# A change to a kernel

A Trainium2 kernel in Tile for eight cores. Each change is traced through the code before it is run; then its result is given, and at the end why.

## The inputs

From the reference program:

~~~python
D_MODEL = 1024
BATCH = 1
SEQ = 256
DEPTH = 2
N_HEADS = 8
HEAD_DIM = D_MODEL // N_HEADS
ROT_DIM = HEAD_DIM // 4
ROPE_THETA = 500000.0
D_FF = ((8 * D_MODEL // 3 + 255) // 256) * 256
MOBA_BLOCK = 256
MOBA_TOPK = 3
MOBA_Q_CHUNK = 64
SB_Q_BLOCK = 128
N_A_LAYERS = DEPTH // 2
N_B_LAYERS = DEPTH - N_A_LAYERS
DEEPNORM_ALPHA = (2.0 * DEPTH) ** 0.25
DEEPNORM_BETA = (8.0 * DEPTH) ** -0.25
LN_EPS = 1e-5
N_SUB = 3
NEG_INF = -1e30
kernel_name = 'yoco_moba_stickbreak_macaron_deepnorm_adaln'
_drawn_inputs = setup_float32
def setup_float32(seed: int = 0) -> dict:
    key = jax.random.key(0)
    ks = jax.random.split(key, 14)
    d, f = D_MODEL, D_FF
    nrm = jax.random.normal
    return {
        'x': nrm(ks[0], (BATCH, SEQ, d), jnp.float32),
        'c': nrm(ks[1], (BATCH, d), jnp.float32),
        'w_ada': nrm(ks[2], (DEPTH, d, 3 * N_SUB * d), jnp.float32) * (0.1 * d ** -0.5),
        'b_ada': nrm(ks[3], (DEPTH, 3 * N_SUB * d), jnp.float32) * 0.01,
        'ln_g': 1.0 + 0.02 * nrm(ks[4], (DEPTH, N_SUB, d), jnp.float32),
        'ln_b': 0.02 * nrm(ks[5], (DEPTH, N_SUB, d), jnp.float32),
        'w_ffn_in': nrm(ks[6], (DEPTH, 2, d, 2 * f), jnp.float32) * d ** -0.5,
        'w_ffn_out': nrm(ks[7], (DEPTH, 2, f, d), jnp.float32) * (f ** -0.5 * DEEPNORM_BETA),
        'w_qkv_a': nrm(ks[8], (N_A_LAYERS, d, 3 * d), jnp.float32) * d ** -0.5,
        'w_q_b': nrm(ks[9], (N_B_LAYERS, d, d), jnp.float32) * d ** -0.5,
        'w_kv_ada': nrm(ks[10], (d, 2 * d), jnp.float32) * (0.1 * d ** -0.5),
        'b_kv_ada': nrm(ks[11], (2 * d,), jnp.float32) * 0.01,
        'w_kv_b': nrm(ks[12], (d, 2 * d), jnp.float32) * d ** -0.5,
        'w_o': nrm(ks[13], (DEPTH, d, d), jnp.float32) * (d ** -0.5 * DEEPNORM_BETA),
    }
def setup_float32(seed=0):
    import zlib
    import numpy as np
    out = dict(_drawn_inputs(seed))
    spreads = {}
    factors = {'b_ada': 8.0, 'b_kv_ada': 8.0}
    for name, (base, spread) in spreads.items():
        noise = np.random.default_rng([zlib.crc32(name.encode()), seed]).standard_normal(out[name].shape)
        drawn = base * np.exp(spread * noise) if base else spread * noise
        out[name] = __import__('jax').numpy.asarray(drawn.astype(out[name].dtype))
    for name, factor in factors.items():
        out[name] = (out[name] * factor).astype(out[name].dtype)
    return out
def setup_inputs():
    return {k: jnp.asarray(v).astype(jnp.bfloat16) for k, v in setup_float32(0).items()}
~~~

## The kernel

This version passes the check below. Parts that the changes do not touch are left out, as marked.

~~~python
import numpy as np
import ml_dtypes
import concourse.bass as bass
import concourse.tile as tile
from concourse import mybir
BF = mybir.dt.bfloat16
F32 = mybir.dt.float32
I32 = mybir.dt.int32
ACT = mybir.ActivationFunctionType
ALU = mybir.AluOpType
AX = mybir.AxisListType
D = 1024
FF = 2816
FS = FF // 8
# ... lines 15 to 19 left out
def input_shard_spec():
    return {
        "c": (None, C8),
        "w_ada": (None, C8, None),
        "w_ffn_out": (None, None, C8, None),
        "w_q_b": (None, None, C8),
        "w_kv_ada": (C8, None),
        "w_o": (None, C8, None),
    }
def _tables():
    half = 16
    inv = np.power(500000.0, -np.arange(half, dtype=np.float64) * 2.0 / 32)
    ang = (np.arange(256, dtype=np.float32)[:, None] * inv.astype(np.float32)[None, :]).astype(np.float64)
    cos, sin = np.cos(ang), np.sin(ang)
    f = np.zeros((128, 384), np.float32)
    f[:, 0:128] = np.eye(128)
# ... lines 36 to 43 left out
    q = np.arange(128)[:, None]
    k = np.arange(128)[None, :]
    b = np.zeros((128, 384), np.float32)
    b[:, 0:128] = np.eye(128)
    b[:, 128:256] = np.where(k <= q, 0.0, -1e30)
    b[:, 256:384] = np.where(k < q, 0.0, -1e30)
    oh = np.zeros((8, 128, 8), np.float32)
# ... lines 51 to 53 left out
class Plan:
    def __init__(self):
# ... lines 56 to 58 left out
        self.cur = None
        self.gap = 0.0
    def add(self, gen, at=None, prio=0.0):
        st = [gen, self.cur[1] if at is None and self.cur else (at or 0.0), None, prio]
        st[2] = next(gen, None)
        if st[2] is not None:
            self.streams.append(st)
    def mark(self, name):
        self.marks[name] = self.cur[1]
    def run(self):
        while self.streams:
            best = None
            for st in self.streams:
                req = st[2]
                while isinstance(req, str) and req in self.marks:
                    st[1] = max(st[1], self.marks[req])
                    self.cur = st
                    req = st[2] = next(st[0], None)
                if req is None or isinstance(req, str):
                    continue
                start = max(st[1], self.free.get(req[0], 0.0))
                key = start + st[3]
                if best is None or key < best[0]:
                    best = (key, start, st)
            self.streams = [st for st in self.streams if st[2] is not None]
            if best is None:
                assert not self.streams, "streams wait for marks that are never set"
                return
            _, start, st = best
            eng, dur, lat = st[2]
            self.gap = start - self.free.get(eng, 0.0)
# ... lines 90 to 92 left out
    def emit(self, st, start):
        self.cur = st
        st[2] = next(st[0], None)
def kernel(tc, ins, outs):
    nc = tc.nc
    G8 = [list(range(8))]
# ... lines 99 to 102 left out
    pid = nc.sync.partition_id()
    x, out = ins["x"], outs[0]
    with (
        tc.sbuf_pool(name="const", bufs=1) as cp,
        tc.sbuf_pool(name="recv", bufs=1) as rp,
# ... lines 108 to 113 left out
    ):
# ... lines 115 to 118 left out
        ada0 = cp.tile([128, 11264], BF, name="ada0", tag="ada")
        adaA = ada0[:, 0:2048]
        xin = cp.tile([128, 2, 1024], BF, name="xin")
# ... lines 122 to 124 left out
        vec2 = cp.tile([96, 128], BF, name="vec2")
        win = [cp.tile([128, 8, 2, FS], BF, name=f"win{i}", tag=f"win{i}") for i in range(3)]
        wout = [cp.tile([128, 3, 1024], BF, name=f"wout{i}", tag=f"wout{i}") for i in range(3)]
        wqkv = cp.tile([128, 8, 3, 128], BF, name="wqkv")
# ... lines 129 to 187 stand in the diff
        nc.vector.memset(onesf[:], 1.0)
        cols = cp.tile([128, 2], BF, name="cols")
        nc.vector.memset(cols[:, 0:1], 1.0)
        nc.vector.memset(cols[:, 1:2], 1024.0)
        steps = cp.tile([128, 2], F32, name="steps")
        nc.vector.memset(steps[:, 0:1], 0.0)
        nc.vector.memset(steps[:, 1:2], D * D * EPS / 8)
        yrecv = [[rp.tile([128, 8, 128], BF, name=f"yr{n}_{h}") for h in range(2)] for n in range(2)] * 3
# ... lines 196 to 204 stand in the diff
                cc.remote_dma_broadcast_einops(dst[:], src, remote_sem=s, repeat="R p f -> S p R f")
                cc.wait_inc(s, 16, acquire=[dst[:]])
            def a2a(dst, src):
                s = next(sems)
                cc.remote_dma_broadcast_einops(dst[:], src, remote_sem=s, rearrange="R p S f -> S p R f")
                cc.wait_inc(s, 16, acquire=[dst[:]])
            plan = Plan()
            PE, VE, SE, PL = "pe", "ve", "se", "pl"
            L = 0.15
            junk_mm = cp.tile([128, 512], BF, name="junk_mm")
            nc.gpsimd.memset(junk_mm[:], 0.0)
            def fill(dst, n):
# ... lines 217 to 223 stand in the diff
            cond = cp.tile([128, 1], BF, name="cond")
            mod0 = cp.tile([128, 72], F32, name="mod0")
            mod1 = cp.tile([128, 88], F32, name="mod1")
            vT = [cp.tile([128, n], F32, name=f"vT{i}") for i, n in enumerate((72, 88, 96))]
            lng, lnb = vT[2][:, 0:48], vT[2][:, 48:96]
            vT1x = cp.tile([128, 88], F32, name="vT1x")
# ... lines 230 to 232 left out
            def ada_mm(pieces, i):
                nb = sum(n for _, n in pieces)
                pa = pbg.tile([128, nb], F32, name="pa", tag="bg")
                o = 0
                for t, n in pieces:
                    for b in range(n):
                        nc.tensor.matmul(pa[:, o : o + 1], t[:, b * 128 : (b + 1) * 128], cond[:], start=True, stop=True)
                        o += 1
                return pa, nb
            def ada_send(pa, nb, i):
                sa = cp.tile([128, nb], F32, name=f"sa{i}")
                nc.vector.tensor_copy(sa[:], pa[:])
                gather(mrecv[i], sa[:])
            def ada_sum(dst, i):
                nc.vector.tensor_reduce(dst, mrecv[i][:].rearrange("p r b -> p b r"), axis=AX.X, op=ALU.add)
            def vec_T(i, t, n):
                pt = pbg.tile([128, n], BF, name="pvt", tag="bg")
                nc.tensor.transpose(pt[:], t[:], ctab[0:n, 0:n])
                return pt
            nc.scalar.activation(ct[:], cvec[:], ACT.Tanh, scale=0.5)
            nc.vector.tensor_scalar(ct[:], ct[:], 1.0, 0.5, op0=ALU.add, op1=ALU.mult)
            nc.vector.tensor_tensor(cond[:], ct[:], cvec[:], op=ALU.mult)
            pw = pmm.tile([128, 512], F32, name="pw", tag="mm")
            fill(pw[:], 4)
            pa, nb = ada_mm([(adaA, 16)], 0)
            ada_send(pa, nb, 0)
            pt = vec_T(0, vec0, 72)
            nc.vector.tensor_copy(vT[0][:], pt[:])
            xT = [cp.tile([128, 8, 128], BF, name=f"xT{h}") for h in range(2)]
            for h in range(2):
                pt = pmm.tile([128, 8, 128], BF, name="pxt", tag="mm")
# ... lines 264 to 270 stand in the diff
            for h in range(2):
                for k in range(8):
                    if k % 2 == 0:
                        nc.vector.tensor_scalar(
                            h0[h][:, k, :], xT[h][:, k, :], mod0[:, 8 + k : 9 + k], mod0[:, k : k + 1], op0=ALU.mult, op1=ALU.add
                        )
                    elif k in (1, 5, 7):
                        nc.scalar.activation(
                            h0[h][:, k, :], xT[h][:, k, :], ACT.Identity, bias=mod0[:, k : k + 1], scale=mod0[:, 8 + k : 9 + k]
                        )
                    else:
                        nc.gpsimd.tensor_scalar(
                            h0[h][:, k, :], xT[h][:, k, :], mod0[:, 8 + k : 9 + k], mod0[:, k : k + 1], op0=ALU.mult, op1=ALU.add
                        )
            plan.free = {PE: 9.5, VE: 10.5, SE: 10.5, PL: 5.0}
            def pick(src, r):
                junk = wp.tile([128, 8], F32, name="junk")
                nc.vector.scalar_tensor_tensor(junk[:], src, 1.0, oh[:], op0=ALU.mult, op1=ALU.mult, accum_out=r)
# ... lines 289 to 294 stand in the diff
            def vec(name):
                return cp.tile([128, 1], F32, name=name)
            def norm_mod(tag, ln, shift, scale):
                g = cp.tile([128, 8], F32, name=f"G{tag}")
                bb = cp.tile([128, 8], F32, name=f"B{tag}")
                gb = cp.tile([128, 8, 2], BF, name=f"GB{tag}")
                nc.vector.scalar_tensor_tensor(g[:], scale, 1.0, lng[:, ln * 8 : ln * 8 + 8], op0=ALU.add, op1=ALU.mult)
                nc.vector.scalar_tensor_tensor(bb[:], scale, 1.0, lnb[:, ln * 8 : ln * 8 + 8], op0=ALU.add, op1=ALU.mult)
                Go[tag] = vec(f"Go{tag}")
                GB[tag] = gb
                yield VE, 0.2, L
                pick(g[:], Go[tag][:])
                nc.vector.tensor_add(bb[:], bb[:], shift)
                nc.vector.tensor_scalar_mul(gb[:, :, 0], g[:], -1.0 / D)
                nc.vector.tensor_scalar_mul(gb[:, :, 1], bb[:], 1.0 / (16 * D))
            def prep(n):
# ... lines 311 to 315 left out
                nc.vector.tensor_scalar(gt[:], modv(gl, gj), 1.0, w, op0=ALU.add, op1=ALU.mult)
                if n < 6:
                    l, j = (0, 3 * n) if n < 3 else (1, 3 * (n - 3))
                    yield from norm_mod(n, m, modv(l, j), modv(l, j + 1))
                gate[m] = vec(f"gate{m}")
                pick(gt[:], gate[m][:])
                if n < 6:
# ... lines 323 to 326 left out
                    yield VE, 0.3, L
                    nc.vector.tensor_mul(gG[m][:], gate[m][:], Go[n][:])
                    nc.vector.tensor_scalar_mul(ga[:], ga[:], ALPHA)
                    nc.vector.tensor_scalar_mul(ba[:], ba[:], ALPHA)
                    lnab[n] = (ga, ba)
                plan.mark(f"prep{n}")
            def col_fix(tag, pieces):
                tot = sum(p[0].shape[-1] for p in pieces)
                r = cp.tile([2, tot], BF, name=f"cf{tag}")
                o = 0
                for p in pieces:
                    n = p[0].shape[-1]
                    yield PE, 8 * n / 2400 + 0.03, L
                    pc = pbg.tile([2, n], F32, name="pc", tag="bg")
                    for k in range(8):
                        nc.tensor.matmul(pc[:], GB[tag][:, k, :], p[k], start=k == 0, stop=k == 7)
                    yield SE, 0.4, L
                    nc.scalar.copy(r[:, o : o + n], pc[:])
                    o += n
                fix[tag] = r
                plan.mark(f"fix{tag}")
            def rsqrt(v):
                y = wp.tile([128, 1], I32, name="rq_y", bufs=4)
                yield VE, 0.07, L
                nc.vector.tensor_scalar(y[:], v[:].bitcast(I32), -0.5, MAGIC, op0=ALU.mult, op1=ALU.add)
# ... lines 352 to 354 left out
                nc.vector.scalar_tensor_tensor(a[:], y0, y0, v[:], op0=ALU.mult, op1=ALU.mult)
                b = wp.tile([128, 1], F32, name="rq_b", bufs=4)
                yield VE, 0.07, L
                nc.vector.scalar_tensor_tensor(b[:], a[:], 10 / 3, a[:], op0=ALU.subtract, op1=ALU.mult)
                r = wp.tile([128, 1], F32, name="rq_r", bufs=4)
                yield VE, 0.07, L
                nc.vector.scalar_tensor_tensor(r[:], b[:], 5.0, y0, op0=ALU.add, op1=ALU.mult)
                return r[:]
            def stats(n, h):
                s = wp.tile([128, 2], F32, name="st_s", bufs=3)
                yield VE, 0.25, L
                nc.vector.tensor_reduce(s[:], srecv[n - 1][h][:].rearrange("p r f -> p f r"), axis=AX.X, op=ALU.add)
                v = wp.tile([128, 1], F32, name="st_v", bufs=3)
                ms = wp.tile([128, 2], BF, name="st_ms", bufs=3)
                nc.vector.scalar_tensor_tensor(v[:], s[:, 0:1], s[:, 0:1], s[:, 1:2], op0=ALU.mult, op1=ALU.subtract, reverse1=True)
                nc.vector.tensor_copy(ms[:, 0:1], s[:, 0:1])
                yc = yield from rsqrt(v)
                sc = cp.tile([128, 4], F32, name=f"sc{n}_{h}")
                yield VE, 0.45, L
                nc.vector.scalar_tensor_tensor(ms[:, 1:2], v[:], 6.0, yc, op0=ALU.mult, op1=ALU.mult)
                nc.vector.tensor_scalar_mul(sc[:, 0:1], yc, D * 3 / 16)
                nc.vector.scalar_tensor_tensor(sc[:, 1:2], yc, D * D * 9 / 128, yc, op0=ALU.mult, op1=ALU.mult)
                nc.vector.tensor_scalar_mul(sc[:, 2:3], yc, D * 3 / 8)
                nc.vector.scalar_tensor_tensor(sc[:, 3:4], yc, 3 / 8, s[:, 0:1], op0=ALU.mult, op1=ALU.mult)
                yield PE, 0.06, L
                pm = ptr.tile([2, 128], BF, name="pm", tag="tr")
                nc.tensor.transpose(pm[:], ms[:], ident)
                mr = cp.tile([2, 128], BF, name=f"mr{n}_{h}")
                yield VE, 0.13, L
                nc.vector.tensor_copy(mr[:], pm[:])
                sc_all[n, h], mr_all[n, h] = sc, mr
                plan.mark(f"st{n}_{h}")
            def next_res(n, h):
                sc = sc_all[n, h]
                dg = wp.tile([128, 2, 128], F32, name="dg")
                yield SE, 0.6, L
                nc.scalar.activation(dg[:, 0, :], identf, ACT.Copy, scale=sc[:, 2:3])
                nc.scalar.activation(dg[:, 1, :], identf, ACT.Copy, scale=sc[:, 3:4])
                yield PE, 0.45, L
# ... lines 394 to 401 left out
                yield SE, 0.3, L
                nc.scalar.activation(t[:], a[:], ACT.Identity, scale=lnab[n][0][:], bias=lnab[n][1][:])
                t_all[n, h] = t
                if n < 5:
                    yield f"prep{n + 1}"
                    yield SE, 0.3, L
                    tg = wp.tile([128, 128], F32, name="tg", bufs=3)
                    nc.scalar.activation(tg[:], t[:], ACT.Copy, scale=Go[n + 1][:])
                    tg_all[n, h] = tg
                plan.mark(f"t{n}_{h}")
            def evac(n, h, po, scale):
                ys = wp.tile([128, 8, 128], BF, name="ysend", bufs=3)
# ... lines 414 to 430 stand in the diff
                yield VE, 0.26, L
                nc.vector.scalar_tensor_tensor(z[:], pz[:, 0:128], gate[n][:], t_all[n, h][:], op0=ALU.mult, op1=ALU.add)
                zz = wp.tile([128, 2, 128], BF, name="zz")
                yield SE, 0.4, L
                nc.scalar.copy(zz[:, 0, :], z[:])
                nc.scalar.activation(zz[:, 1, :], z[:], ACT.Square)
                yield PE, 0.06, L
                for j in range(2):
# ... lines 439 to 447 stand in the diff
                yield from next_res(n + 1, h)
            def send_k(h, z):
                zk = wp.tile([128, 128], BF, name="zk")
                yield SE, 0.3, L
                nc.scalar.activation(zk[:], z[:], ACT.Copy, scale=Go["k"][:])
                yield PL, 0.05, 2.2
                gather(krecv[h], zk[:])
                plan.mark(f"zk{h}")
            def finish(n, h):
                yield f"t{n}_{h}"
                yield f"prep{n + 1}"
                yield PE, 0.45, L
                pz = psm.tile([128, 130], F32, name="pz", tag="sm")
                fill_gap(pz[:, 0:128], 0.06)
                for r in range(8):
                    nc.tensor.matmul(pz[:, 0:128], yrecv[n][h][:, r, :], ident, start=r == 0, stop=r == 7)
                zg = wp.tile([128, 128], BF, name="zg")
# ... lines 465 to 471 stand in the diff
                pg = pmm.tile([128, FS], F32, name="pg", tag="mm")
                pu = pmm.tile([128, FS], F32, name="pu", tag="mm")
                fill_gap(pg[:], 0.2)
                for k in range(4):
                    nc.tensor.matmul(pg[:], src[:, k, :], wi[:, k, 0, :], start=k == 0, stop=False)
                    nc.tensor.matmul(pu[:], src[:, k, :], wi[:, k, 1, :], start=k == 0, stop=False)
                yield PE, 1.18, 0.0
                for k in range(4, 8):
                    nc.tensor.matmul(pg[:], src[:, k, :], wi[:, k, 0, :], start=False, stop=n == 0 and k == 7)
                    nc.tensor.matmul(pu[:], src[:, k, :], wi[:, k, 1, :], start=False, stop=n == 0 and k == 7)
                hr = r2 = 0.5
                if n > 0:
                    yield f"fix{n}"
                    yield f"st{n}_{h}"
                    hr, r2 = sc_all[n, h][:, 0:1], sc_all[n, h][:, 1:2]
                    yield PE, 0.3, L
                    nc.tensor.matmul(pg[:], mr_all[n, h][:], fix[n][:, 0:FS], start=False, stop=True)
                    nc.tensor.matmul(pu[:], mr_all[n, h][:], fix[n][:, FS : 2 * FS], start=False, stop=True)
                th = wp.tile([128, FS], F32, name="th")
                yield SE, 0.35, L
                nc.scalar.activation(th[:], pg[:], ACT.Tanh, scale=hr)
                q1 = wp.tile([128, FS], F32, name="q1")
                yield VE, 0.44, L
                nc.vector.scalar_tensor_tensor(q1[:], th[:], 1.0, pg[:], op0=ALU.add, op1=ALU.mult)
                act = wp.tile([128, FS], BF, name="act")
                yield VE, 0.44, L
                nc.vector.scalar_tensor_tensor(act[:], pu[:], r2, q1[:], op0=ALU.mult, op1=ALU.mult)
                yield PE, 0.16, L
                pt = ptr.tile([128, 3, 128], BF, name="pat", tag="tr")
                for j in range(3):
                    m = min(128, FS - j * 128)
                    nc.tensor.transpose(pt[0:m, j, :], act[:, j * 128 : j * 128 + m], ident)
                aT = wp.tile([128, 3, 128], BF, name="aT")
                yield VE, 0.2, L
                nc.vector.tensor_copy(aT[:, 0:2, :], pt[:, 0:2, :])
                nc.scalar.copy(aT[0:96, 2, :], pt[0:96, 2, :])
                yield PE, 1.28, L
                po = [pmm.tile([128, 512], F32, name=f"po{i}", tag="mm") for i in range(2)]
                fill_gap(po[0][:], 0.22)
                for i in range(2):
                    for j in range(3):
                        m = min(128, FS - j * 128)
                        nc.tensor.matmul(
                            po[i][:], aT[0:m, j, :], wo_[0:m, j, i * 512 : (i + 1) * 512], start=j == 0, stop=j == 2
                        )
                plan.mark(f"out{n}_{h}")
                yield from send_y(n, h, po, None)
            kT = {}
            vv = {}
            def proj(n, h, src, w, cnt, tag):
                yield PE, 8 * cnt / 2400 + 0.05, 0.0
                p = pmm.tile([128, cnt], F32, name="pproj", tag="mm")
                fill_gap(p[:], max(cnt, 64) / 2400)
                for k in range(8):
                    nc.tensor.matmul(p[:], src[:, k, :], w(k), start=k == 0, stop=False)
                yield f"fix{tag}"
                yield f"st{n}_{h}"
                yield PE, cnt / 2400, L
                nc.tensor.matmul(p[:], mr_all[n, h][:], fix[tag][:], start=False, stop=True)
                return p
            def scores(qT, l, h, mask):
                s = pmm.tile([128, 256], F32, name="psc", tag="mm")
                for j in range(h + 1):
                    o = s[:, j * 128 : (j + 1) * 128]
                    nc.tensor.matmul(o, qT, kT[l, j], start=True, stop=j != h)
                    if j == h:
                        nc.tensor.matmul(o, ident, mask, start=False, stop=True)
                return s[:, 0 : (h + 1) * 128]
            def att_out(n, l, h, P, scale):
                yield PE, 0.06 * (h + 1), L
                pt = ptr.tile([128, h + 1, 128], BF, name="ptt", tag="tr")
                for j in range(h + 1):
                    nc.tensor.transpose(pt[:, j, :], P[:, j * 128 : (j + 1) * 128], ident)
                PT = wp.tile([128, 2, 128], BF, name="PT")
                yield VE, 0.2, L
                nc.vector.tensor_copy(PT[:, 0 : h + 1, :], pt[:])
                yield PE, 0.06 * (h + 1), L
                pot = psm.tile([128, 128], F32, name="pot", tag="sm")
# ... lines 550 to 554 left out
                yield PE, 0.43, L
                po = [pmm.tile([128, 512], F32, name=f"po{i}", tag="mm") for i in range(2)]
                for i in range(2):
                    nc.tensor.matmul(po[i][:], ot[:], wo[l][:, i * 512 : (i + 1) * 512], start=True, stop=True)
                yield from send_y(n, h, po, scale)
            def attn_a(n, h, src):
                p = yield from proj(n, h, src, lambda k: wqkv[:, k, :, :], 384, 1)
# ... lines 562 to 570 left out
                plan.free[SE] = max(plan.free[SE], plan.cur[1]) + 0.55
                yield VE, 0.5, L
                nc.scalar.activation(qk[:, :, 32:128], pv[:, :, 32:128], ACT.Copy, scale=rs)
                nc.scalar.activation(v[:], p[:, 256:384], ACT.Copy, scale=rs)
                nc.vector.scalar_tensor_tensor(ra[:], pv[:, :, 0:32], rs, tc_, op0=ALU.mult, op1=ALU.mult)
                nc.vector.scalar_tensor_tensor(rb[:, :, 0:16], pv[:, :, 16:32], rs, ts0, op0=ALU.mult, op1=ALU.mult)
                nc.vector.scalar_tensor_tensor(rb[:, :, 16:32], pv[:, :, 0:16], rs, ts1, op0=ALU.mult, op1=ALU.mult)
                yield VE, 0.15, L
                nc.vector.tensor_add(qk[:, :, 0:32], ra[:], rb[:])
                yield PE, 0.11, L
                pt = ptr.tile([128, 2, 128], BF, name="pqk", tag="tr")
                for j in range(2):
                    nc.tensor.transpose(pt[:, j, :], qk[:, j, :], ident)
                qkT = cp.tile([128, 2, 128], BF, name=f"qkT{h}")
                yield VE, 0.2, L
                nc.vector.tensor_copy(qkT[:], pt[:])
                kT[0, h] = qkT[:, 1, :]
                plan.mark(f"ka{h}")
                if h:
                    yield "ka0"
                yield PE, 0.06 * (h + 2), L
# ... lines 592 to 599 left out
                yield SE, 0.3 + 0.1 * h, L
                nc.scalar.activation(P[:, 0 : (h + 1) * 128], s, ACT.Exp, bias=mx[:], scale=SCALE, accum_out=sm[:])
                ri = wp.tile([128, 1], F32, name="ri")
                nc.vector.reciprocal(ri[:], sm[:])
                yield from att_out(n, 0, h, P, ri[:])
            def kv_b(h):
                yield f"zk{h}"
                p = yield from proj(3, h, krecv[h], lambda k: wkv[:, k, :, :], 256, "k")
                kb = wp.tile([128, 128], BF, name="kb")
                v = cp.tile([128, 128], BF, name=f"vb{h}")
                vv[1, h] = v
                yield SE, 0.5, L
                nc.scalar.activation(kb[:], p[:, 0:128], ACT.Copy, scale=sc_all[3, h][:, 2:3])
                nc.scalar.activation(v[:], p[:, 128:256], ACT.Copy, scale=sc_all[3, h][:, 2:3])
                yield PE, 0.06, L
                pt = ptr.tile([128, 128], BF, name="pkt", tag="tr")
                nc.tensor.transpose(pt[:], kb[:], ident)
                k = cp.tile([128, 128], BF, name=f"kbT{h}")
                yield SE, 0.2, L
                nc.scalar.copy(k[:], pt[:])
                kT[1, h] = k[:]
                plan.mark(f"kb{h}")
            def attn_b(n, h, src):
                p = yield from proj(n, h, src, lambda k: wq[:, k, :], 128, 4)
                qb = wp.tile([128, 128], BF, name="qb")
                yield SE, 0.25, L
                nc.scalar.activation(qb[:], p[:], ACT.Copy, scale=sc_all[n, h][:, 2:3])
                yield PE, 0.06, L
                pt = ptr.tile([128, 128], BF, name="pqt", tag="tr")
                nc.tensor.transpose(pt[:], qb[:], ident)
                qT = wp.tile([128, 128], BF, name="qbT")
                yield VE, 0.15, L
                nc.vector.tensor_copy(qT[:], pt[:])
                for j in range(h + 1):
                    yield f"kb{j}"
                yield PE, 0.06 * (h + 2), L
# ... lines 636 to 638 left out
                yield SE, 0.25 + 0.1 * h, L
                nc.scalar.activation(keep[:, 0:K], s, ACT.Tanh, scale=SCALE / 2)
                yield VE, 0.15 + 0.1 * h, L
                nc.vector.tensor_scalar(keep[:, 0:K], keep[:, 0:K], -0.5, 0.5, op0=ALU.mult, op1=ALU.add)
# ... lines 643 to 645 left out
                nc.vector.tensor_tensor_scan(
                    pr[:, 0:K][:, ::-1], keep[:, 0:K][:, ::-1], keep[:, 0:K][:, ::-1], 1.0, op0=ALU.mult, op1=ALU.bypass
# ... lines 648 to 651 left out
                yield from att_out(n, 1, h, P, None)
            def half_stream(h):
                for n in range(6):
                    src = h0[h] if n == 0 else zrecv[n - 1][h]
                    if n in (0, 2, 3, 5):
                        i = {0: 0, 2: 1, 3: 2, 5: 3}[n]
                        yield f"win{i}"
                        yield from ffn(n, h, src, win[i], wout[i])
                    elif n == 1:
                        yield from attn_a(n, h, src)
                    else:
                        yield from attn_b(n, h, src)
                    if n < 5:
                        yield from finish(n, h)
                yield from last(h)
            def ada_stream(i, pieces, dst, bias):
                yield PE, 0.027 * sum(n for _, n in pieces), L
                pa, nb = ada_mm(pieces, i)
# ... lines 670 to 676 stand in the diff
                nc.vector.tensor_add(dst, dst, bias)
            def win_pieces(w):
                return [[w[:, k, g, :] for k in range(8)] for g in range(2)]
            def flat(w):
                return [[w[:, k].rearrange("p a b -> p (a b)") for k in range(8)]]
# ... lines 682 to 742 stand in the diff
                nc.scalar.activation(dgg[:], identf, ACT.Copy, scale=gate[5][:])
                yield PE, 0.25, L
                pgb = pbg.tile([128, 128], F32, name="pgb", tag="bg")
                nc.tensor.matmul(pgb[:], onesf[:], dgg[:], start=True, stop=True)
                yield SE, 0.3, L
                nc.scalar.copy(gbc[:], pgb[:])
                plan.mark("gbc")
            gbc = cp.tile([128, 128], F32, name="gbc")
            srck = ins["w_kv_b"].rearrange("(k p) f -> p k f", p=128)
            def at(t):
                plan.cur[1] = max(plan.cur[1], t)
            def last(h):
                yield f"t5_{h}"
                yield "gbc"
                yield PE, 0.2, L
# ... lines 758 to 760 left out
                yield SE, 0.3, L
                nc.scalar.copy(tT[:], ptt[:])
                yield PE, 0.45, L
                pz = psm.tile([128, 128], F32, name="pz5", tag="sm")
                for r in range(8):
                    nc.tensor.matmul(pz[:], ident, yrecv[5][h][:, r, :], start=r == 0, stop=r == 7)
                zl = wp.tile([128, 128], F32, name="zl")
                yield VE, 0.26, L
                nc.vector.tensor_mul(zl[:], pz[:], gbc[:])
# ... lines 770 to 772 left out
                yield PL, 0.05, 2.2
# ... lines 774 to 784 left out
                nc.vector.tensor_scalar_add(v[:], mv[:, 1:2], EPS)
                yc = yield from rsqrt(v)
                rs = wp.tile([128, 1], F32, name="frs")
                nb = wp.tile([128, 1], F32, name="fnb")
                yield VE, 0.2, L
                nc.vector.tensor_scalar_mul(rs[:], yc, 3 / 8)
                nc.vector.scalar_tensor_tensor(nb[:], yc, -3 / 8, mv[:, 0:1], op0=ALU.mult, op1=ALU.mult)
                o = wp.tile([128, 1024], BF, name="o")
                for i in range(2):
                    sl = slice(i * 512, (i + 1) * 512)
                    yield SE, 0.5, L
                    nc.scalar.activation(o[:, sl], zr[:, sl], ACT.Identity, bias=nb[:], scale=rs[:])
                    yield VE, 0.6, L
                    nc.vector.tensor_mul(o[:, sl], o[:, sl], gfin[:, sl])
                    nc.vector.tensor_add(o[:, sl], o[:, sl], bfin[:, sl])
                    nc.sync.dma_start(out=out[0, h * 128 : (h + 1) * 128, sl], in_=o[:, sl])
            for i in range(3):
# ... lines 802 to 806 stand in the diff
~~~

## The check

Each version is built for the chip and then run in the instruction-level simulator with its race detector on. The run must end, and the outputs must be finite and agree with the reference within bounds. A version can fail by a data race, a semaphore race, a deadlock, NaN or inf, wrong values, a read of memory that it has not written, or a refusal by the build. The simulator fills memory that was never written with NaN and refuses most reads of bytes that still belong to an earlier tile. Tile gives a tile its slot at its first write; tiles of one tag take their slots in the order in which the code first writes them, while other ready work may be reordered; a deadlock over slots is found when the kernel is built.

## Change 1, to the kernel above

~~~diff
--- before.py
+++ after.py
@@ -129,59 +129,66 @@
         wkv = cp.tile([128, 8, 2, 128], BF, name="wkv")
         wq = cp.tile([128, 8, 128], BF, name="wq")
         wo = [cp.tile([128, 1024], BF, name=f"wo{i}") for i in range(2)]
-        window = []
-        def dma(out, in_, w=3):
-            d = nc.sync.dma_start(out=out, in_=in_)
-            if len(window) >= w:
-                tc.add_manual_dep(
-                    d.ins, window[-w].ins.name,
-                    mybir.DependencyInfo(mybir.DependencyClass.Sync, mybir.DependencyReason.DATA), reason="pace loads",
-                )
-            window.append(d)
-        def load_win(i):
+        queue = []
+        def dma(out, in_, size=None):
+            queue.append((size or int(np.prod(out.shape)) * 2, lambda: nc.sync.dma_start(out=out, in_=in_)))
+        def pump(size, after=None):
+            while queue and size > 0:
+                n, go = queue.pop(0)
+                d = go()
+                size -= n
+                if after is not None:
+                    tc.add_manual_dep(
+                        d.ins, after.ins.name,
+                        mybir.DependencyInfo(mybir.DependencyClass.Sync, mybir.DependencyReason.DATA), reason="pace loads",
+                    )
+                    after = None
+        def load_win(i, step=2):
             src = ins["w_ffn_in"][i // 2, i % 2].rearrange("(k p) f -> p k f", p=128)
-            for k0 in range(0, 8, 2):
+            for k0 in range(0, 8, step):
                 for gu in range(2):
-                    dma(out=win[i][:, k0 : k0 + 2, gu, :], in_=src[:, k0 : k0 + 2, bass.ds(pid * FS + gu * FF, FS)])
+                    dma(win[i][:, k0 : k0 + step, gu, :], src[:, k0 : k0 + step, bass.ds(pid * FS + gu * FF, FS)])
         def load_wout(i):
             src = ins["w_ffn_out"][i // 2, i % 2]
             for j in range(3):
                 m = min(128, FS - j * 128)
-                dma(out=wout[i][0:m, j, :], in_=src[j * 128 : j * 128 + m])
-        def load_ada(dst, src, n):
-            for o in range(0, n, 768):
-                m = min(768, n - o)
-                dma(out=dst[:, o : o + m], in_=src[:, o : o + m])
+                dma(wout[i][0:m, j, :], src[j * 128 : j * 128 + m])
+        def load_ada(dst, src, n, step=1024):
+            for o in range(0, n, step):
+                m = min(step, n - o)
+                dma(dst[:, o : o + m], src[:, o : o + m])
         nc.sync.dma_start(out=cvec[:], in_=ins["c"].rearrange("a p -> p a"))
         nc.sync.dma_start(out=adaA, in_=ins["w_ada"][0, :, 0:2048])
         nc.scalar.dma_start(out=ctab[:], in_=bT[:, :])
-        nc.sync.dma_start(out=xin[:, 0], in_=x[0, 0:128, :])
-        nc.sync.dma_start(out=xin[:, 1], in_=x[0, 128:256, :])
+        nc.scalar.dma_start(out=xin[:], in_=x[0].rearrange("(h p) d -> p h d", p=128))
         nc.scalar.dma_start(out=vec0[:], in_=ins["b_ada"][0].rearrange("(r p) -> r p", p=128))
         load_win(0)
+        pump(1 << 30)
         nc.scalar.dma_start(out=vec2[0:48], in_=ins["ln_g"].rearrange("l j (c p) -> (l j c) p", p=128))
         nc.scalar.dma_start(out=vec2[48:96], in_=ins["ln_b"].rearrange("l j (c p) -> (l j c) p", p=128))
         nc.sync.dma_start(out=xown[:], in_=x[0].rearrange("(h p) d -> p h d", p=128)[:, :, bass.ds(pid * 128, 128)])
         nc.sync.dma_start(out=oh[:], in_=oT_[bass.ds(pid, 1)].rearrange("a p c -> p (a c)"))
-        load_ada(ada0[:, 2048:5120], ins["w_ada"][0, :, 2048:5120], 3072)
+        load_ada(ada0[:, 2048:5120], ins["w_ada"][0, :, 2048:5120], 3072, 1536)
         load_wout(0)
+        pump(1 << 30)
         nc.sync.dma_start(out=ftile[:], in_=fT[:, :])
         nc.sync.dma_start(out=vec1[0:72], in_=ins["b_ada"][1].rearrange("(r p) -> r p", p=128))
         nc.sync.dma_start(out=vec1[72:88], in_=ins["b_kv_ada"].rearrange("(r p) -> r p", p=128))
         srcq = ins["w_qkv_a"][0].rearrange("(k p) f -> p k f", p=128)
         for j in range(3):
-            dma(out=wqkv[:, :, j, :], in_=srcq[:, :, bass.ds(pid * 128 + j * 1024, 128)])
-        dma(out=wo[0][:], in_=ins["w_o"][0])
+            dma(wqkv[:, :, j, :], srcq[:, :, bass.ds(pid * 128 + j * 1024, 128)])
         load_ada(ada0[:, 5120:9216], ins["w_ada"][0, :, 5120:9216], 4096)
+        dma(wo[0][:], ins["w_o"][0])
         load_win(1)
         load_wout(1)
         gfin = cp.tile([128, 1024], BF, name="gfin")
         bfin = cp.tile([128, 1024], BF, name="bfin")
         def late_loads():
-            dma(out=wq[:], in_=ins["w_q_b"][0].rearrange("(k p) f -> p k f", p=128))
-            dma(out=wo[1][:], in_=ins["w_o"][1])
-            dma(out=gfin[:], in_=ins["ln_g"][1, 2:3, :].to_broadcast([128, 1024]))
-            dma(out=bfin[:], in_=ins["ln_b"][1, 2:3, :].to_broadcast([128, 1024]))
+            dma(wq[:], ins["w_q_b"][0].rearrange("(k p) f -> p k f", p=128))
+            dma(wo[1][:], ins["w_o"][1])
+        def last_loads():
+            dma(gfin[:], ins["ln_g"][1, 2:3, :].to_broadcast([128, 1024]))
+            dma(bfin[:], ins["ln_b"][1, 2:3, :].to_broadcast([128, 1024]))
         ident = ctab[:, 0:128]
         identf = ftile[:, 0:128]
         onesf = cp.tile([128, 128], F32, name="onesf")
@@ -196,9 +203,9 @@
         zrecv = [[rp.tile([128, 8, 128], BF, name=f"zr{n}_{h}") for h in range(2)] for n in range(2)] * 3
         srecv = [[rp.tile([128, 8, 2], F32, name=f"sr{n}_{h}") for h in range(2)] for n in range(5)]
         krecv = [rp.tile([128, 8, 128], BF, name=f"kr_{h}") for h in range(2)]
-        mrecv = [rp.tile([128, 8, nb], F32, name=f"mr{i}") for i, nb in enumerate((16, 24, 32, 88))]
+        mrecv = [rp.tile([128, 8, nb], F32, name=f"mr{i}") for i, nb in enumerate((16, 24, 32, 40, 48))]
         shared = [t[:] for g in (*yrecv[:2], *zrecv[:2], *srecv) for t in g] + [t[:] for t in (*krecv, *mrecv)]
-        with tc.collective(replica_groups=G8, shared_outs=shared, sems=40) as cc:
+        with tc.collective(replica_groups=G8, shared_outs=shared, sems=41) as cc:
             sems = iter(cc.sems)
             def gather(dst, src):
                 s = next(sems)
@@ -217,7 +224,7 @@
                 for _ in range(n):
                     nc.tensor.matmul(dst, junk_mm[:, 0:128], junk_mm[:, 0 : dst.shape[-1]], start=True, stop=True)
             def fill_gap(dst, per):
-                n = int((plan.gap - 0.15) / per)
+                n = int((plan.gap * 0.7 - 0.15) / per)
                 if n > 0:
                     fill(dst, min(n, 48))
             ct = cp.tile([128, 1], F32, name="ct")
@@ -264,7 +271,7 @@
                 for k in range(8):
                     nc.tensor.transpose(pt[:, k, :], xin[:, h, k * 128 : (k + 1) * 128], ident)
                 nc.scalar.copy(xT[h][:], pt[:])
-            fill(pw[:], 6)
+            fill(pw[:], 2)
             ada_sum(mod0[:, 0:16], 0)
             nc.vector.tensor_add(mod0[:, 0:16], mod0[:, 0:16], vT[0][:, 0:16])
             nc.vector.tensor_scalar_add(mod0[:, 8:16], mod0[:, 8:16], 1.0)
@@ -289,6 +296,7 @@
             def modv(l, j):
                 if l == 0:
                     return mod0[:, j * 8 : (j + 1) * 8]
+                j = j if j < 3 else j + 2
                 return mod1[:, j * 8 : (j + 1) * 8]
             Go, GB, gate, gG, lnab, fix = {}, {}, {}, {}, {}, {}
             weights = {}
@@ -414,17 +422,18 @@
                 lo, hi = (ys[:, o : o + 4, :].rearrange("p a b -> p (a b)") for o in (0, 4))
                 if scale is None:
                     nc.scalar.copy(lo, po[0][:])
-                    nc.vector.tensor_copy(hi, po[1][:])
+                    d = nc.vector.tensor_copy(hi, po[1][:])
                 else:
                     nc.scalar.activation(lo, po[0][:], ACT.Copy, scale=scale)
-                    nc.vector.tensor_scalar(hi, po[1][:], scale, None, op0=ALU.mult)
-                return ys
+                    d = nc.vector.tensor_scalar(hi, po[1][:], scale, None, op0=ALU.mult)
+                return ys, d
             def send_y(n, h, po, scale):
                 plan.free[SE] = max(plan.free[SE], plan.cur[1]) + 0.5
                 yield VE, 0.6, L
-                ys = evac(n, h, po, scale)
-                yield PL, 0.05, 2.4
+                ys, d = evac(n, h, po, scale)
+                yield PL, 0.05, 2.0
                 a2a(yrecv[n][h], ys[:])
+                pump(300_000, d)
             def side(n, h, pz):
                 z = cp.tile([128, 128], F32, name=f"z{n}_{h}")
                 z_all[n, h] = z
@@ -439,9 +448,10 @@
                     nc.tensor.matmul(pz[:, 128 + j : 129 + j], zz[:, j, :], cols[:, j : j + 1], start=True, stop=True)
                 ss = wp.tile([128, 2], F32, name="ss")
                 yield VE, 0.07, L
-                nc.vector.tensor_add(ss[:], pz[:, 128:130], steps[:])
-                yield PL, 0.05, 1.6
+                d = nc.vector.tensor_add(ss[:], pz[:, 128:130], steps[:])
+                yield PL, 0.05, 1.3
                 gather(srecv[n][h], ss[:])
+                pump((500_000, 1_300_000)[h], d)
                 if n == 2:
                     plan.add(send_k(h, z))
                 yield from stats(n + 1, h)
@@ -465,7 +475,7 @@
                 yield VE, 0.26, L
                 nc.vector.scalar_tensor_tensor(zg[:], pz[:, 0:128], gG[n][:], tg_all[n, h][:], op0=ALU.mult, op1=ALU.add)
                 plan.add(side(n, h, pz))
-                yield PL, 0.05, 2.2
+                yield PL, 0.05, 1.9
                 gather(zrecv[n][h], zg[:])
             def ffn(n, h, src, wi, wo_):
                 yield PE, 1.18, 0.0
@@ -670,7 +680,7 @@
                 plan.mark(f"ada{i}")
                 yield VE, 0.1, L
                 ada_send(pa, nb, i)
-                yield PL, 0.05, 2.6
+                yield PL, 0.05, 2.2
                 yield VE, 0.3, L
                 ada_sum(dst, i)
                 yield VE, 0.1, L
@@ -682,61 +692,78 @@
             def until(t):
                 yield "nop", 0.0, 0.0
             def prep_stream():
-                yield VE, 0.2, L
+                yield PE, 0.65, L
+                pa, nb = ada_mm([(ada0[:, 2048:5120], 24)], 1)
+                yield VE, 0.1, L
+                ada_send(pa, nb, 1)
+                plan.cur[1] += 0.3
+                yield PE, 0.3, L
                 pt = vec_T(2, vec2, 96)
+                yield VE, 0.2, L
                 nc.vector.tensor_copy(vT[2][:], pt[:])
+                yield PE, 0.15, L
                 pt = pbg.tile([128, 2, 128], BF, name="pxo", tag="bg")
                 for h in range(2):
                     nc.tensor.transpose(pt[:, h, :], xown[:, h, :], ident)
+                yield SE, 0.4, L
                 for h in range(2):
                     t_all[0, h] = cp.tile([128, 128], F32, name=f"t0_{h}")
                     nc.scalar.activation(t_all[0, h][:], pt[:, h, :], ACT.Copy, scale=ALPHA)
-                at(13.5)
-                yield from ada_stream(1, [(ada0[:, 2048:5120], 24)], mod0[:, 16:40], vT[0][:, 16:40])
+                plan.cur[1] += 1.0
+                yield VE, 0.3, L
+                ada_sum(mod0[:, 16:40], 1)
+                yield VE, 0.1, L
+                nc.vector.tensor_add(mod0[:, 16:40], mod0[:, 16:40], vT[0][:, 16:40])
                 yield from prep(1)
                 for h in range(2):
                     yield SE, 0.3, L
                     tg_all[0, h] = cp.tile([128, 128], F32, name=f"tg0_{h}")
                     nc.scalar.activation(tg_all[0, h][:], t_all[0, h][:], ACT.Copy, scale=Go[1][:])
                     plan.mark(f"t0_{h}")
-                at(19.0)
+                at(21.0)
                 yield from col_fix(1, flat(wqkv))
-                at(23.0)
+                at(24.0)
                 yield from ada_stream(2, [(ada0[:, 5120:9216], 32)], mod0[:, 40:72], vT[0][:, 40:72])
                 ada1 = cp.tile([128, 11264], BF, name="ada1", tag="ada")
-                load_ada(ada1[:, 0:9216], ins["w_ada"][1, :, :], 9216)
+                load_ada(ada1[:, 0:3072], ins["w_ada"][1, :, 0:3072], 3072, 1536)
                 load_ada(ada1[:, 9216:11264], ins["w_kv_ada"][:, :], 2048)
                 load_win(2)
                 for j in range(2):
-                    dma(out=wkv[:, :, j, :], in_=srck[:, :, bass.ds(pid * 128 + j * 1024, 128)])
+                    dma(wkv[:, :, j, :], srck[:, :, bass.ds(pid * 128 + j * 1024, 128)])
                 load_wout(2)
+                load_ada(ada1[:, 3072:9216], ins["w_ada"][1, :, 3072:9216], 6144)
                 late_loads()
                 yield VE, 0.3, L
                 pt = vec_T(1, vec1, 88)
-                nc.vector.tensor_copy(vT1x[:], pt[:])
+                nc.vector.tensor_copy(vT1x[:, 0:24], pt[:, 0:24])
+                nc.vector.tensor_copy(vT1x[:, 24:40], pt[:, 72:88])
+                nc.vector.tensor_copy(vT1x[:, 40:88], pt[:, 24:72])
                 yield from prep(2)
-                at(29.0)
+                at(32.0)
                 yield from col_fix(2, win_pieces(win[1]))
                 yield "out0_1"
                 win.append(cp.tile([128, 8, 2, FS], BF, name="win3", tag="win0"))
                 wout.append(cp.tile([128, 3, 1024], BF, name="wout3", tag="wout0"))
                 load_win(3)
                 load_wout(3)
+                last_loads()
                 plan.mark("win3")
-                at(40.0)
-                yield from ada_stream(3, [(ada1, 88)], mod1[:], vT1x[:])
+                at(41.0)
+                yield from ada_stream(3, [(ada1[:, 0:3072], 24), (ada1[:, 9216:11264], 16)], mod1[:, 0:40], vT1x[:, 0:40])
                 yield from prep(3)
-                yield from norm_mod("k", 2, mod1[:, 72:80], mod1[:, 80:88])
+                yield from norm_mod("k", 2, mod1[:, 24:32], mod1[:, 32:40])
+                at(47.0)
+                yield from col_fix(3, win_pieces(win[2]))
+                yield from col_fix("k", flat(wkv))
+                at(56.0)
+                yield from ada_stream(4, [(ada1[:, 3072:9216], 48)], mod1[:, 40:88], vT1x[:, 40:88])
+                for h in range(2):
+                    plan.add(kv_b(h), prio=0.3)
                 yield from prep(4)
                 yield from prep(5)
                 yield from prep(6)
-                at(47.0)
-                yield from col_fix(3, win_pieces(win[2]))
-                yield from col_fix("k", flat(wkv))
-                for h in range(2):
-                    plan.add(kv_b(h), prio=0.3)
                 yield from col_fix(4, [[wq[:, k, :] for k in range(8)]])
-                at(60.0)
+                at(68.0)
                 yield from col_fix(5, win_pieces(win[3]))
                 yield SE, 0.3, L
                 dgg = cp.tile([128, 128], F32, name="dgg")
@@ -802,5 +829,6 @@
                 plan.marks[f"win{i}"] = 0.0
             plan.add(half_stream(0), at=10.2, prio=0.0)
             plan.add(half_stream(1), at=11.2, prio=0.05)
-            plan.add(prep_stream(), at=11.0, prio=0.4)
+            plan.add(prep_stream(), at=14.0, prio=0.4)
             plan.run()
+            assert not queue
~~~

### Trace

1. Hunks in order.
   - Loads: `dma` now only appends a closure and a size. `pump(size, after)` pops and issues, and its first load waits on `after`.
   - `load_win`/`load_ada` get steps. `xin` becomes one load. `gfin`/`bfin` move to `last_loads`.
   - `mrecv` becomes five tiles (16, 24, 32, 40, 48), and sems go from 40 to 41.
   - `fill_gap` and `fill` are shortened. `modv` skips two columns for j >= 3.
   - `evac` returns `d`. `send_y` pumps 300_000; `side` pumps 500_000 (h=0) or 1_300_000 (h=1).
   - Plan latencies change.
   - `prep_stream` is reordered: ada 1 is inlined, and old ada 3 (88 columns) splits into 3 (40) and 4 (48).
   - `assert not queue` is added.

2. Semaphores. Uses: mrecv 5, yrecv 12, zrecv 10, srecv 10, krecv 2, and `last` at least 2, printed only in part. That gives 41, matching `sems=41`; the old count was 40 with four mrecv. The count agrees.

3. `modv` for l=1. Layout: columns 0:24 are layer-1 j 0..2, 24:40 are kv, 40:88 are j 3..8. j=3 maps to 5, column 40; j=8 maps to 10, columns 80:88. The bias copies `pt[:, 72:88]` to 24:40 and `pt[:, 24:72]` to 40:88 agree. `norm_mod("k")` reads 24:32 and 32:40, which are the kv shift and scale. The indices hold.

4. Closures. `lambda: nc.sync.dma_start(out=out, in_=in_)` captures the parameters of each `dma` call, not a loop variable. No late-binding fault.

5. The manual dependency keeps its direction: the new load waits on an already written vector instruction. That instruction precedes it in the trace and needs only loads issued before it, so no cycle appears.

6. Main question: is each load traced before the first instruction that reads it? A load still in `queue` does not exist for Tile, so an earlier-traced matmul would read bytes nobody wrote. Item sizes in bytes:
   - `wqkv` 3 x 262144; ada0 tail 4 x 262144; `wo[0]` 262144
   - a win 8 x 180224; a wout 262144 + 262144 + 196608
   - ada1 head 2 x 393216; kv_ada 2 x 262144; `wkv` 2 x 262144
   - ada1 tail `load_ada(ada1[:, 3072:9216], ..., 6144)` 6 x 262144; wq and wo1 262144 each

7. Pumps of n=0. Each `send_y(0,*)` takes two items: wqkv 0 and 1, then wqkv 2 and ada0 first. `side(0,0)` takes two ada0 pieces. `side(0,1)` takes the last ada0 piece, wo0 and five win1 pieces. Walking `Plan` by hand, wqkv is complete near 20.3, and `col_fix(1)` comes later (`at(21.0)`). ada 2's PE step waits behind both `attn_a` projections, to about 29, while the `side(0,1)` pump falls near 26.6. Both are closed.

8. Win1 for `col_fix(2)`. Three pieces are left. `send_y(1,0)` takes two; `send_y(1,1)` takes the last and one wout1. Those sends fall near 36 to 37. ada 2's VE step is held behind attention work and its gather costs 2.25, so `col_fix(2)` starts near 38. It holds with a small margin, though some request lines are not printed.

9. n=1 sides. `side(1,0)` takes two wout1 pieces and ada1 first. `side(1,1)` takes ada1 second, both kv pieces and three win2. ada 3 reads `ada1[:, 0:3072]` and `9216:11264`. Its PE step follows both pieces of `col_fix(2)`, and the ffn chunks have better priority, so it lands in the mid 40s; the pump is near 41. Closed.

10. n=2. The two sends take four win2 pieces. `side(2,0)` takes the last win2 piece (180224, leaving 319776) and both wkv. `col_fix(3)` g=0 needs only pieces already issued. g=1 needs the last one; its PE key lies about 0.7 after the `side(2,0)` pump. `side(2,1)`: 1300000 - 720896 (wout2) = 579104, then three ada1 tail pieces, and it stops. Three tail pieces remain: columns 6144:9216.

11. Who issues those three? The next pumps are `send_y(3,0)` (two pieces) and `send_y(3,1)` (the last piece, then wq). `side(3,*)` cannot help, since `finish(3,h)` waits for `prep4`, which follows ada 4. Is `ada_stream(4, [(ada1[:, 3072:9216], 48)], ...)` traced after both sends? No mark orders it. It has only `at(56.0)` and the position after `col_fix("k", ...)`.

12. Times, with T the time of `prep3`. T is at least about 45, since ada 3 is held to 41 and adds its PE step, a 2.25 gather and the vector steps. zrecv for n=3 arrives near T+3.4. Both ffn halves take four PE chunks to T+8.1. `col_fix(3)` g=1 then runs and `fix3` is set near T+10. From `fix3`, H0 needs 0.3, 0.35, 0.44, 0.44, 0.16, 0.2, 1.28 and 0.6 plus latencies, about 5.0, before its send's pump; H1 about 6.3. After `fix3` the prep stream needs one 0.88 PE step and one 0.4 SE step, about 2.3 with contention. So ada 4 is ready near T+12.3 with key T+12.7, just ahead of H0's 1.28 step near T+12.8.

13. Could priority 0.4 rescue it? If both 1.28 steps went first, ada 4 would take PE near T+15.3, key T+15.7; `send_y(3,1)` pumps near T+16.2. The last piece, `ada1[:, 8192:9216]`, is still queued. If `fix3` were early, ada 4 falls near max(56, T+10) against `send_y(3,1)` near T+13.5, with T above 45. `at(56.0)` does not cover this either.

14. Cross-check by total. Popped through `side(2,1)`: 9,043,968 bytes. Needed through the ada1 tail: 9,830,400. The gap of 786,432 exceeds any one item's overshoot, so another order of the earlier pumps does not close it.

15. Consequence. `ada_mm` matmuls read columns of ada1 whose load is traced later. Tile sees no earlier writer, so no wait is made. ada1 sits in the slot of ada0, and ada0 too wrote none of its own bytes for these columns since taking the tag as ada1. The read meets unwritten bytes or an old tile's bytes.

16. Weighing. Semaphore count, layout, closures and early loads hold. The forecast fault is the ada 4 matmul reading unissued tail pieces of ada1. It depends on the build-time plan, whose hidden request lines leave some doubt. The read check would meet it before any output differs.

Verdict before the run: it reads memory that it has not written, or goes out of bounds (chance of passing: 23 in 100).

### Result

The version read memory that it had not written, or went out of bounds.

~~~text
concourse.bass_interp.WorkerFailure: Worker process crashed during simulation: 1 (exit code 1), 2 (exit code 1), 3 (exit code 1), 4 (exit code 1), 5 (exit code 1), 7 (exit code 1)
Worker 1 raised RuntimeError: Attempt to read data for sbuf tensor win2_131 (id: 18) accessed memory that's uninitialized
(The other workers' errors are in this exception's `raised`, and on stderr.)
~~~

## Trying a fix

The message names `win2_131`: a read of `win[2]` met bytes never written. It names no instruction. `dma` now only queues a load, and only `pump` issues it, but no mark orders `pump` before the reads in `col_fix`. After `side(1,1)` three of the eight `win2` pieces are out; the sends of n=2 bring seven, leaving the eighth to `side(2,0)`. `col_fix(3, win_pieces(win[2]))` waits for no pump, so step 10's 0.7 margin is only an estimate; that read is the likely one. A repair must issue every queued load up to a tensor's last piece before its first read. Larger pump budgets would still rest on planned times. A ticket per tensor, checked at the readers, also covers `ada1`'s tail from step 12, `wqkv`, `wkv`, `wq`, `wo`, `wout`, `gfin` and `bfin`.

~~~diff
--- before.py
+++ after.py
@@ -130,5 +130,5 @@
         wq = cp.tile([128, 8, 128], BF, name="wq")
         wo = [cp.tile([128, 1024], BF, name=f"wo{i}") for i in range(2)]
-        queue = []
+        queue, sent, due = [], [], {}
         def dma(out, in_, size=None):
             queue.append((size or int(np.prod(out.shape)) * 2, lambda: nc.sync.dma_start(out=out, in_=in_)))
@@ -136,4 +136,5 @@
             while queue and size > 0:
                 n, go = queue.pop(0)
+                sent.append(n)
                 d = go()
                 size -= n
@@ -144,4 +145,9 @@
                     )
                     after = None
+        def stamp(key):
+            due[key] = len(sent) + len(queue)
+        def need(key):
+            while len(sent) < due[key]:
+                pump(1)
         def load_win(i, step=2):
             src = ins["w_ffn_in"][i // 2, i % 2].rearrange("(k p) f -> p k f", p=128)
@@ -149,4 +155,5 @@
                 for gu in range(2):
                     dma(win[i][:, k0 : k0 + step, gu, :], src[:, k0 : k0 + step, bass.ds(pid * FS + gu * FF, FS)])
+            stamp((0, 2, 3, 5)[i])
         def load_wout(i):
             src = ins["w_ffn_out"][i // 2, i % 2]
@@ -154,4 +161,5 @@
                 m = min(128, FS - j * 128)
                 dma(wout[i][0:m, j, :], src[j * 128 : j * 128 + m])
+            stamp(("out", (0, 2, 3, 5)[i]))
         def load_ada(dst, src, n, step=1024):
             for o in range(0, n, step):
@@ -178,6 +186,9 @@
         for j in range(3):
             dma(wqkv[:, :, j, :], srcq[:, :, bass.ds(pid * 128 + j * 1024, 128)])
+        stamp(1)
         load_ada(ada0[:, 5120:9216], ins["w_ada"][0, :, 5120:9216], 4096)
+        stamp("ada2")
         dma(wo[0][:], ins["w_o"][0])
+        stamp("wo0")
         load_win(1)
         load_wout(1)
@@ -186,8 +197,11 @@
         def late_loads():
             dma(wq[:], ins["w_q_b"][0].rearrange("(k p) f -> p k f", p=128))
+            stamp(4)
             dma(wo[1][:], ins["w_o"][1])
+            stamp("wo1")
         def last_loads():
             dma(gfin[:], ins["ln_g"][1, 2:3, :].to_broadcast([128, 1024]))
             dma(bfin[:], ins["ln_b"][1, 2:3, :].to_broadcast([128, 1024]))
+            stamp("fin")
         ident = ctab[:, 0:128]
         identf = ftile[:, 0:128]
@@ -346,4 +360,5 @@
                     n = p[0].shape[-1]
                     yield PE, 8 * n / 2400 + 0.03, L
+                    need(tag)
                     pc = pbg.tile([2, n], F32, name="pc", tag="bg")
                     for k in range(8):
@@ -480,4 +495,5 @@
             def ffn(n, h, src, wi, wo_):
                 yield PE, 1.18, 0.0
+                need(n)
                 pg = pmm.tile([128, FS], F32, name="pg", tag="mm")
                 pu = pmm.tile([128, FS], F32, name="pu", tag="mm")
@@ -517,4 +533,5 @@
                 nc.scalar.copy(aT[0:96, 2, :], pt[0:96, 2, :])
                 yield PE, 1.28, L
+                need(("out", n))
                 po = [pmm.tile([128, 512], F32, name=f"po{i}", tag="mm") for i in range(2)]
                 fill_gap(po[0][:], 0.22)
@@ -531,4 +548,5 @@
             def proj(n, h, src, w, cnt, tag):
                 yield PE, 8 * cnt / 2400 + 0.05, 0.0
+                need(tag)
                 p = pmm.tile([128, cnt], F32, name="pproj", tag="mm")
                 fill_gap(p[:], max(cnt, 64) / 2400)
@@ -564,4 +582,5 @@
                 nc.vector.tensor_copy(ot[:], pot[:])
                 yield PE, 0.43, L
+                need(f"wo{l}")
                 po = [pmm.tile([128, 512], F32, name=f"po{i}", tag="mm") for i in range(2)]
                 for i in range(2):
@@ -677,4 +696,5 @@
             def ada_stream(i, pieces, dst, bias):
                 yield PE, 0.027 * sum(n for _, n in pieces), L
+                need(f"ada{i}")
                 pa, nb = ada_mm(pieces, i)
                 plan.mark(f"ada{i}")
@@ -728,9 +748,12 @@
                 load_ada(ada1[:, 0:3072], ins["w_ada"][1, :, 0:3072], 3072, 1536)
                 load_ada(ada1[:, 9216:11264], ins["w_kv_ada"][:, :], 2048)
+                stamp("ada3")
                 load_win(2)
                 for j in range(2):
                     dma(wkv[:, :, j, :], srck[:, :, bass.ds(pid * 128 + j * 1024, 128)])
+                stamp("k")
                 load_wout(2)
                 load_ada(ada1[:, 3072:9216], ins["w_ada"][1, :, 3072:9216], 6144)
+                stamp("ada4")
                 late_loads()
                 yield VE, 0.3, L
@@ -817,4 +840,5 @@
                 nc.vector.tensor_scalar_mul(rs[:], yc, 3 / 8)
                 nc.vector.scalar_tensor_tensor(nb[:], yc, -3 / 8, mv[:, 0:1], op0=ALU.mult, op1=ALU.mult)
+                need("fin")
                 o = wp.tile([128, 1024], BF, name="o")
                 for i in range(2):
~~~

Each reader of a weight that no `pump(1 << 30)` issues first pops the queue through that tensor's ticket, so its load stands earlier in the trace and Tile orders the two. Forced loads carry no pacing dependency but wait only for earlier instructions, so they add no cycle. Every key is stamped before its reader can run, by start order or by the `prep` and `win3` marks. What remains is a hidden fault in left-out lines, slot order or numerical bounds. Chance of passing: 85 in 100.

The patched version passed the check.

The run confirms that calling `need` before the readers lets the version pass; it does not show which read failed first, nor test any hunk alone, and the patched version was not run on a chip. The patch cures the order. A load that `need` forces out gets no "pace loads" dependency, and `need(n)` asks for all of `win` before the first four `k` steps. The try says that all of a tensor's pieces must be issued before its first read; that is stricter than the rule, since a read needs only the loads of the bytes it reads. A mark set after the `pump` that issues those loads, and awaited by the reader, would also order them (not run).

## Why change 1 failed

The rule that decides the case comes from the stated check: a version fails by a read of memory that it has not written. Outside a Tile loop, Tile by itself makes a read wait only for a write that stands earlier in the trace, and a closure in `queue` is not in the trace. Before the change `dma` called `nc.sync.dma_start` at once, so each load was traced when `load_win` ran. On a chip (not run), the matmul would have no load to wait for and could take stale SBUF bytes.

The trace in hindsight. The cause was reached in kind, on the wrong buffer: steps 6 and 11 ask whether a load is traced before its reader, but the finding is `ada1`, while the message names `win2`.

Step 10 cleared the failing tile by a guess, "about 0.7 after the `side(2,0)` pump". Its byte counts recount correctly, but the margin rests on estimated plan times and left-out scheduler lines; the result contradicts clearing `win2`.

Step 15, "ada0 too wrote none of its own bytes for these columns", is false of the earlier tile: `ada0[:, 2048:5120]` and `ada0[:, 5120:9216]` were loaded, so an old tile's data lay there.

Step 1 says that `modv` skips two columns for j >= 3. It adds 2 to `j`, and each `j` is eight columns, so it skips 16, as step 3 has it.

Step 14 draws more than its totals give: every pump may overshoot its budget by part of an item and these overshoots add up, so comparing the gap with one item's overshoot does not rule out another order.

Whether the ada 4 read would also fail stays open (not run). The patched version excludes it with `need(f"ada{i}")` and `stamp("ada4")`.

To carry over. When loads are deferred into a queue drained by byte budgets, require for every reader something in the code, a forced pop or an awaited mark, that puts the loads of the bytes it reads before it; a margin in the plan's estimated times does not do that.
